# A change to a kernel

A Trainium2 kernel in Tile. Each change is traced through the code before it is run; then its result is given, and at the end why.

## The inputs

From the reference program:

~~~python
D_MODEL = 1024
BATCH = 1
SEQ = 2048
DEPTH = 1
D_MIX = D_MODEL
HG_HEADS = 4
HG_DK = 128
HG_DV = 128
HG_WIDTH = HG_HEADS * HG_DV
HG_CHUNK = 64
SA_HEADS = 4
SA_HEAD_DIM = 64
SA_WIDTH = SA_HEADS * SA_HEAD_DIM
IDX_HEADS = 8
IDX_DIM = 32
IDX_TOPK_MAX = 256
IDX_TOPK_DIV = 4
Q_BLOCK = 128
CV_WIDTH = D_MIX - HG_WIDTH - SA_WIDTH
CV_WIDTH_FILTER = 31
D_FF = 4 * D_MODEL
N_MOD = 6
EPS = 1e-6
NEG_BIG = -1e30
TINY = 1e-30
IN_SIZES = (
    HG_HEADS * HG_DK,
    HG_HEADS * HG_DK,
    HG_WIDTH,
    HG_WIDTH,
    SA_WIDTH,
    SA_WIDTH,
    SA_WIDTH,
    IDX_HEADS * IDX_DIM,
    IDX_DIM,
    IDX_HEADS,
    2 * CV_WIDTH,
)
D_IN = sum(IN_SIZES)
kernel_name = "hymba_hgrn2_dsa_conformer_trunk"
_drawn_inputs = setup_inputs
def setup_inputs(seed: int = 0) -> dict:
    key = jax.random.key(seed)
    ks = jax.random.split(key, 17)
    f32 = jnp.float32
    n = lambda k, shape, s: jax.random.normal(k, shape, f32) * s
    return {
        "x": n(ks[0], (BATCH, SEQ, D_MODEL), 1.0),
        "c": n(ks[1], (BATCH, D_MODEL), 1.0),
        "ada_w": n(ks[2], (DEPTH, D_MODEL, N_MOD * D_MODEL), 0.5 * D_MODEL ** -0.5),
        "ada_b": n(ks[3], (DEPTH, N_MOD * D_MODEL), 0.02),
        "norm_mix_w": 1.0 + n(ks[4], (DEPTH, D_MODEL), 0.05),
        "norm_mlp_w": 1.0 + n(ks[5], (DEPTH, D_MODEL), 0.05),
        "w_in": n(ks[6], (DEPTH, D_MODEL, D_IN), D_MODEL ** -0.5),
        "hg_lb_logits": n(ks[7], (DEPTH, HG_HEADS * HG_DK), 1.0),
        "hg_onorm_w": 1.0 + n(ks[8], (DEPTH, HG_WIDTH), 0.05),
        "cv_w": n(ks[9], (DEPTH, CV_WIDTH_FILTER, CV_WIDTH), CV_WIDTH_FILTER ** -0.5),
        "cv_b": n(ks[10], (DEPTH, CV_WIDTH), 0.02),
        "cv_ln_w": 1.0 + n(ks[11], (DEPTH, CV_WIDTH), 0.05),
        "cv_ln_b": n(ks[12], (DEPTH, CV_WIDTH), 0.02),
        "w_out": n(ks[13], (DEPTH, D_MIX, D_MODEL), D_MIX ** -0.5),
        "mlp_w1": n(ks[14], (DEPTH, D_MODEL, D_FF), D_MODEL ** -0.5),
        "mlp_w2": n(ks[15], (DEPTH, D_FF, D_MODEL), D_FF ** -0.5),
        "final_norm_w": 1.0 + n(ks[16], (D_MODEL,), 0.05),
    }
def setup_inputs(seed=0):
    import zlib
    import numpy as np
    out = dict(_drawn_inputs(seed))
    spreads = {}
    factors = {'norm_mix_w': 4.873,
     'hg_onorm_w': 8.0,
     'cv_b': 64.0,
     'cv_ln_w': 64.0,
     'cv_ln_b': 200.0,
     'norm_mlp_w': 8.0}
    for name, (base, spread) in spreads.items():
        noise = np.random.default_rng([zlib.crc32(name.encode()), seed]).standard_normal(out[name].shape)
        drawn = base * np.exp(spread * noise) if base else spread * noise
        out[name] = __import__('jax').numpy.asarray(drawn.astype(out[name].dtype))
    for name, factor in factors.items():
        out[name] = (out[name] * factor).astype(out[name].dtype)
    return out
~~~

## The kernel

This version passes the check below. Parts that the changes do not touch are left out, as marked.

~~~python
from contextlib import ExitStack
import concourse.bass as bass
import concourse.tile as tile
from concourse import mybir
from concourse.masks import make_identity
from concourse._compat import with_exitstack
F32 = mybir.dt.float32
F32R = mybir.dt.float32r
BF16 = mybir.dt.bfloat16
I16 = mybir.dt.int16
U8 = mybir.dt.uint8
U16 = mybir.dt.uint16
U32 = mybir.dt.uint32
AF = mybir.ActivationFunctionType
OP = mybir.AluOpType
PSUM = bass.MemoryType.PSUM
AX = mybir.AxisListType
P = 128
D = 1024
L = 2048
TB = 512
NB = L // TB
NK = D // P
DFF = 4096
HH = 4
NEG_BIG = -1e30
TINY = 1e-30
EPS = 1e-6
TOPK = 256
PASSES = 8
AIM, WINDOW, STEP = 252.25, 4.5, 1.0 / 1024.0
LAM = 0.135
FAR = -2.0e30
TAPS = 31
FAST = 979
HA, HE, HF, HC = 0, 0, 0, 0
XP = '0111000000000111'
VB, GB, ZB = 3, 2, 3
HUB, FBB, HPM = 1, 2, 0
KO, NPF = 2, 2
AK = [1, 2]
PTB, PM, LB, LB2 = 1, 1, 4, 4
PREP = 14
R1 = [1126, 1216, 1594]
R2 = [900, 1950, 940]
AXB = 1
NX = 20
STG = 4
TA, TA2 = '11111111', '11111111'
PQ = 3
TSW, FEW = 'Y', 'Z'
EQ = 1
LOP = 'GVVG,VVGG,GVV,GVVV,VVGG'
NTS = 24
TM = 1
PF, PS, WR, WH, WL = 2, 1, 2, 4, 4
WQ, AQ, AB = 0, 0, 3
HP = 0
CT = 2
CR = 2002
LP = 0
BG = ['idx', 'tk', 'at', 'ada']
J1 = 6
CB = 1
HB, MR, GQ, SB = 8, 3, 2, 2
SG = {3:7}
O_HQ, O_HF, O_HI, O_HG = 0, 512, 1024, 1536
O_SQ, O_SK, O_SV = 2048, 2304, 2560
O_IQ, O_IK, O_IW = 2816, 3072, 3104
O_CA, O_CB = 3112, 3368
@with_exitstack
def trunk(ctx, tc, x, c, ada_w, ada_b, norm_mix_w, norm_mlp_w, w_in, hg_lb_logits,
# ... lines 73 to 75 left out
    V, A, G, T = nc.vector, nc.scalar, nc.gpsimd, nc.tensor
# ... lines 77 to 83 left out
    cst = ctx.enter_context(tc.tile_pool(name="cst", bufs=1))
    ap = ctx.enter_context(tc.tile_pool(name="act", bufs=1))
    wp = ctx.enter_context(tc.tile_pool(name="wts", bufs=1))
    xp = ctx.enter_context(tc.tile_pool(name="xio", bufs=1))
    pp = ctx.enter_context(tc.tile_pool(name="ps", bufs=1, space=PSUM))
    SP = ExitStack()
    px = {"p": SP.enter_context(tc.tile_pool(name="psx", bufs=1, space=PSUM)), "ax": 3}
    uid = [0]
    def nm(s):
        uid[0] += 1
        return f"{s}_{uid[0]}"
    def dma(o, i):
        return nc.sync.dma_start(o, i)
    def raw32(a):
        return a.bitcast(F32)
    def ps_mm(name="mm"):
        return pp.tile([P, 512], F32, tag="mm", bufs=2, name=nm("mm"))
    def ps_ax():
        return px["p"].tile([P, 512], F32, tag="ax", bufs=min(px["ax"], 2), name=nm("ax"))
    def ps_cx():
        return px["p"].tile([P, 512], F32, tag="cx", bufs=1, name=nm("cx"))
    def ps_ix():
        if px["ax"] == 3:
            return ps_at()
        return px["p"].tile([P, 512], F32, tag="ix", bufs=3 - px["ax"], name=nm("ix"))
    def ps_at():
        return pp.tile([P, 512], F32, tag="at", bufs=2, name=nm("at"))
    def ps_xp(i):
        return {'0': ps_ax, '1': ps_mm, '2': ps_at, '3': ps_po}[XP[i]]()
    turns = [0]
    def ps_rot():
        turns[0] += 1
        return ps_mm() if turns[0] % 3 else ps_ax()
    def ps_po():
        return pp.tile([P, 512], F32, tag="po", bufs=1, name=nm("po"))
    def dram(shape, dt, name):
        return tc.dram_tile(shape, dt, name=name)
# ... lines 121 to 127 left out
    ident = cst.tile([P, P], F32, name="ident")
    make_identity(nc, ident)
    ones = cst.tile([P, 1], F32, name="ones")
    V.memset(ones, 1.0)
    o256 = cst.tile([P, 1], F32, name="o256")
    V.memset(o256, 1.0 / 256.0)
    nhalf = cst.tile([P, 1], F32, name="nhalf")
    V.memset(nhalf, -0.5)
    phalf = cst.tile([P, 1], F32, name="phalf")
    V.memset(phalf, 0.5)
    causal = cst.tile([P, 256], BF16, name="causal")
    V.memset(causal, 0.0)
    G.affine_select(causal[:, P:], causal[:, P:], pattern=[[-1, P]], compare_op=OP.is_ge,
                    fill=NEG_BIG, base=0, channel_multiplier=1)
    crow = xp.tile([8, P], F32, tag="tf", bufs=2, name="crow")
    dma(crow, c[0].rearrange("(r p) -> r p", p=P))
    pt = ps_ax()
    T.transpose(pt[:, :8], crow, ident[:8, :8])
    cact = cst.tile([P, 8], F32, name="cact")
    A.activation(cact, pt[:, :8], AF.Sigmoid)
    V.tensor_tensor(cact, pt[:, :8], cact, OP.mult)
    NROW = 48 + 8 + 8 + 4 + 2 + 2 + 2 + 4
    rows = xp.tile([NROW, P], F32, tag="tf", bufs=2, name="rows")
# ... lines 151 to 158 left out
    cols = cst.tile([P, NROW], F32, name="cols")
# ... lines 160 to 162 left out
    def col(key, i=0, n=1):
        return cols[:, offs[key] + i:offs[key] + i + n]
    def ada_part(pool, wtag, wbufs, acc, sec, c0, w):
        for k in range(NK):
            t = pool.tile([P, w], F32, tag=wtag, bufs=wbufs, name=nm("adw"))
            (nc.gpsimd if AQ else nc.sync).dma_start(t, ada2[k * P:(k + 1) * P, sec * D + c0:sec * D + c0 + w])
            if k == 0:
                V.tensor_scalar(acc, t, cact[:, 0:1], None, op0=OP.mult)
            else:
                V.scalar_tensor_tensor(acc, t, cact[:, k:k + 1], acc, op0=OP.mult, op1=OP.add)
            yield 1.2 * w
    def ada_col(acc, sec, c0, w, dst):
        n = w // P
        t0 = c0 // P
        pt = ps_xp(3)
        for t in range(n):
            T.matmul(pt[:, t:t + 1], acc[:, t * P:(t + 1) * P], ones[:, 0:1], start=True, stop=True)
        V.tensor_tensor(dst[:, t0:t0 + n], pt[:, :n], col("adab", sec * 8 + t0, n), OP.add)
    sh1 = cst.tile([P, NK], F32, name="sh1")
    a1 = cst.tile([P, NK], F32, name="a1")
    sh2 = cst.tile([P, NK], F32, name="sh2")
    a2 = cst.tile([P, NK], F32, name="a2")
    g_d = {2: dram([1, D], F32, "g1_d"), 5: dram([1, D], F32, "g2_d")}
    def ada_half(sec, c0, dst, key, slots):
        acc = hp.tile([P, TB], F32, tag="cu", bufs=2, name=nm("adacc"))
# ... lines 188 to 191 left out
        def part_sum(t, vec, first, last):
            for i in range(n):
                T.matmul(pt[:, i:i + 1], t[:, i * P:(i + 1) * P], vec, start=(first and i == 0),
                         stop=last, skip_group_check=True)
# ... lines 196 to 215 left out
    def ada_scale(dst, key):
        V.scalar_tensor_tensor(dst, dst, 1.0, col(key, 0, 8), op0=OP.add, op1=OP.mult)
    def rpow(dst, src, w, scale):
        G.tensor_scalar(dst, src, scale, EPS, op0=OP.mult, op1=OP.add)
        G.tensor_tensor(dst, dst, nhalf.to_broadcast([P, w]), OP.pow)
    def rstd_of(src, n, dump, name):
        ss = xp.tile([P, 1], F32, tag="ss", bufs=4, name=nm("ss"))
        A.activation(dump, src, AF.Square, accum_out=ss)
        rs = xp.tile([P, 1], F32, tag="rs", bufs=4, name=nm("rs"))
        rpow(rs, ss, 1, 1.0 / n)
        return rs
    def split(src, hi, lo):
        A.copy(hi, src)
        low_part(G, lo, src, hi)
    def low_part(e, lo, src, hi):
        n = lo.shape[1]
        cuts = (0, n // 2, n) if e is G and len(lo.shape) == 3 else (0, n)
        for i, j in zip(cuts, cuts[1:]):
            e.tensor_tensor(lo[:, i:j], src[:, i:j], hi[:, i:j].bitcast(F32), OP.subtract)
    def to_act_steps(xh, acol, bcol, ah, al, mid=None):
        for k in range(NK):
# ... lines 237 to 241 left out
            hi = ap.tile([P, TB], F32R, tag="ah", bufs=8, name=nm("ah"))
            lo = ap.tile([P, TB], F32R, tag="al", bufs=8, name=nm("al"))
            tf = xp.tile([P, TB], F32, tag="tf", bufs=2, name=nm("tf"))
# ... lines 245 to 257 left out
    def to_act(xh, acol, bcol, mid=None):
        act = [], []
        for _ in to_act_steps(xh, acol, bcol, *act, mid):
            pass
        return act
    def fetch_w(pieces, name, kk=NK, m=P):
        raw = wp.tile([P, kk, m], F32, tag="wraw", bufs=WR, name=nm("wraw"))
        for (o0, n, src) in pieces:
            srcs = src if isinstance(src, tuple) else (src,)
            kn = kk // len(srcs)
            for i, s_ in enumerate(srcs):
                dma(raw[:, i * kn:(i + 1) * kn, o0:o0 + n], s_.rearrange("(k p) m -> p k m", p=P))
        return raw, kk, m
    def split_w(raw, kk, m):
        tiles = [], []
        for i in range(2):
            hi = wp.tile([P, kk // 2, m], F32R, tag="whi", bufs=WH, name=nm("whi"))
            lo = wp.tile([P, kk // 2, m], F32R, tag="wlo", bufs=WL, name=nm("wlo"))
            src = raw[:, i * (kk // 2):(i + 1) * (kk // 2)]
            A.copy(hi, src)
            G.tensor_tensor(lo, src, hi.bitcast(F32), OP.subtract)
            tiles[0].append(hi)
            tiles[1].append(lo)
        return tiles
    def by_k(tiles):
        return [t[:, k] for t in tiles for k in range(t.shape[1])]
    specs = []
    fetched = []
    ready = []
    kept = []
    keep = {"win", "wo", "w1", "w2"}
    turn = [0]
    given = []
    def fetch_kept(i, kk, m):
        parts = w_tiles(kk, m)
        for s_ in range(2):
            w_ = 2 * TB // len(parts[s_])
            for n, w in enumerate(parts[s_]):
                dma(raw32(w).rearrange("p k m -> p (k m)"), kept[i][:, s_, n * w_:(n + 1) * w_])
        return parts
    def w_tiles(kk, m):
        turn[0] += 1
        if turn[0] % 3 == 0:
            return [[wp.tile([P, kk, m], F32R, tag="wraw", bufs=WR, name=nm("wk"))] for _ in range(2)]
        return [[wp.tile([P, kk // 2, m], F32R, tag=tag, bufs=bufs, name=nm("wk")) for _ in range(2)]
                for tag, bufs in (("whi", WH), ("wlo", WL))]
    tsum = []
    traws = {}
    def t_fetch(b, g):
        traws[b, g] = ts = [xp.tile([P, 2, TB], F32, tag="xt", bufs=4, name=nm("tr")) for _ in range(4)]
        for t, (c, p) in zip(ts, ((1, 1), (1, 0), (0, 0), (0, 1))):
            row = (4 * g + 2 * p) * P
            dma(t, w2[row:row + 2 * P, c * TB:(c + 1) * TB].rearrange("(k p) m -> p k m", p=P))
    def t_sums(b, g):
        b22, b12, b11, b21 = traws[b, g]
        V.tensor_tensor(b11, b12, b11, OP.subtract)
        V.tensor_tensor(b12, b22, b12, OP.subtract)
        V.tensor_tensor(b22, b22, b11, OP.subtract)
        V.tensor_tensor(b21, b21, b22, OP.subtract)
        traws[b, g] = {"T1": b11, "T3": b12, "T2": b22, "T4": b21}
    def t_split(b, g, name):
        raw = traws[b, g].pop(name)
        parts = w_tiles(2, TB)
        n = 2 // len(parts[0])
        for i, (hi, lo) in enumerate(zip(*parts)):
            A.copy(hi, raw[:, i * n:(i + 1) * n])
            for k in range(n):
                G.tensor_tensor(lo[:, k], raw[:, i * n + k], hi[:, k].bitcast(F32), OP.subtract)
        if not traws[b, g] and g + 1 < SG[b]:
            t_fetch(b, g + 1)
        return parts
    def top_up(pf=1, ps=0):
        more = True
        while more:
            more = False
            while specs and len(fetched) + len(ready) <= pf and not ((specs[0][0] is kept or specs[0][0] is tsum) and fetched):
                sp = specs.pop(0)
                if sp[0] is tsum:
                    ready.append((t_split(*sp[1:]), None))
                elif sp[0] is kept:
                    ready.append((fetch_kept(*sp[1:]), None))
                else:
                    fetched.append((fetch_w(*sp), sp))
            while fetched and len(ready) <= ps:
                f, sp = fetched.pop(0)
                ready.append((split_w(*f), sp))
                more = True
    def next_w(pf=PF, ps=PS):
        top_up(pf, ps)
        w, sp = ready.pop(0)
        given.append((w, sp))
        return [by_k(t) for t in w]
    def keep_w():
        for w, sp in given:
            if sp is not None and sp[1] in keep:
                d = dram([P, 2, TB * 2], F32, f"wk_d{len(kept)}")
                kept.append(d)
                for s_, ts in enumerate(w):
                    for n, t in enumerate(ts):
                        dma(d[:, s_, n * TB:(n + 1) * TB], raw32(t).rearrange("p k m -> p (k m)"))
        given.clear()
    def mm_T(ps, w, act, k_outer=False, mid=None, k0=0, k1=NK):
        hi, lo = w
        ah, al = act
        prod = ((hi, ah), (hi, al), (lo, ah))
        if k_outer:
            order = [(k, p) for k in range(k0, k1) for p in prod]
        else:
            order = [(k, p) for p in prod for k in range(NK)]
        for n, (k, (ww, aa)) in enumerate(order):
            T.matmul(ps, ww[k], aa[k], start=(n == 0 and k0 == 0), stop=(n == len(order) - 1 and k1 == NK))
            if mid is not None and n == 11:
                mid()
    def in_norm(b):
        xts = []
        for t in range(4):
            xt = xp.tile([P, D], F32, tag="xt", bufs=4, name=nm("xt"))
            dma(xt, x2d[b * TB + t * P:b * TB + (t + 1) * P, :])
            dump = xp.tile([P, D], BF16, tag="tf", bufs=2, name=nm("xdump"))
            rs = rstd_of(xt, D, dump, "x")
            V.tensor_scalar(xt, xt, rs, None, op0=OP.mult)
            xts.append(xt)
        return xts
    S1 = ExitStack()
    S1b = ExitStack()
    hp = S1.enter_context(tc.tile_pool(name="hgrn", bufs=1))
    tp = S1b.enter_context(tc.tile_pool(name="tk1", bufs=1, side="right"))
    iw_s = cst.tile([P, 16, 8], F32, name="iw_s")
    S_st = [hp.tile([P, P], F32, name=f"S_st{h}") for h in range(HH)]
    for h in range(HH):
        V.memset(S_st[h], 0.0)
    halo = hp.tile([P, 2, TAPS - 1], F32, name="halo")
    V.memset(halo, 0.0)
    def st(tag, bufs, w=TB, dt=F32, shape=None):
        return hp.tile(shape or [P, w], dt, tag=tag, bufs=bufs, name=nm(tag))
    cvc = cst.tile([P, 2, TAPS], F32, name="cvc")
    lbc = cst.tile([P, 4], F32, name="lbc")
    oml = cst.tile([P, 4], F32, name="oml")
    lbt = cst.tile([P, 4], F32, name="lbt")
    lmask = cst.tile([P, 5, 256], U8, name="lmask")
    zq = cst.tile([P, 14], F32, name="zq")
    gq_ = cst.tile([P, 14], F32, name="gq_")
    i8 = cst.tile([P, 8], F32, name="i8")
    def search_consts():
        w = hp.tile([P, 5, 14], F32, tag="cu", bufs=2, name="sconst")
        ii = hp.tile([P, 14], mybir.dt.int32, tag="fb", bufs=FBB, name="sint")
        na, p_, q_, a_, b_ = [w[:, i] for i in range(5)]
        G.iota(ii, pattern=[[P, 14]], base=2 * P + 1, channel_multiplier=1)
        V.tensor_copy(na, ii)
        V.reciprocal(p_, na)
        V.tensor_scalar(gq_, p_, 0.683, None, op0=OP.mult)
        V.tensor_scalar(p_, p_, float(TOPK), None, op0=OP.mult)
        V.tensor_scalar(q_, p_, -1.0, 1.0, op0=OP.mult, op1=OP.add)
        V.memset(na, LAM)
        G.tensor_tensor(a_, p_, na, OP.pow)
        G.tensor_tensor(b_, q_, na, OP.pow)
        V.tensor_tensor(zq, b_, a_, OP.subtract)
        V.tensor_scalar(zq, zq, 5.0633, None, op0=OP.mult)
        V.reciprocal(p_, p_)
        V.reciprocal(q_, q_)
        V.tensor_tensor(a_, a_, p_, OP.mult)
        V.tensor_tensor(b_, b_, q_, OP.mult)
        V.tensor_tensor(a_, a_, b_, OP.add)
        V.tensor_tensor(gq_, gq_, a_, OP.mult)
        i8i = hp.tile([P, 8], mybir.dt.int32, tag="fb", bufs=FBB, name="i8i")
        G.iota(i8i, pattern=[[1, 8]], base=0, channel_multiplier=0)
        V.tensor_scalar(i8, i8i, 0.5, None, op0=OP.add)
    def late_consts():
        search_consts()
        cvrow = hp.tile([TAPS, 256], F32, tag="hc0", bufs=1, name="cvrow")
        nc.scalar.dma_start(cvrow, cv_w[0])
        pt = ps_ax()
        for i in range(2):
            T.transpose(pt[:, i * 32:i * 32 + TAPS], cvrow[:, i * P:(i + 1) * P], ident[:TAPS, :TAPS])
        V.tensor_copy(cvc, pt[:, :64].rearrange("p (i t) -> p i t", i=2)[:, :, :TAPS])
        V.tensor_tensor(lbt, col("lbl", 0, 4), col("lbl", 0, 4), OP.subtract)
        A.activation(lbt, lbt, AF.Exp)
        V.reciprocal(lbc, lbt)
        V.tensor_tensor(lbt, lbt, lbc, OP.mult)
        V.tensor_tensor(lbc, lbt, lbt, OP.subtract)
        V.tensor_scalar(oml, lbc, -1.0, 1.0, op0=OP.mult, op1=OP.add)
        mwork = hp.tile([P, 256], F32, tag="r", bufs=1, name="mwork")
        for l in range(5):
            h = 1 << l
            ng = 128 // (2 * h)
            V.memset(mwork, 1.0)
            G.affine_select(mwork, mwork, pattern=[[0, 4], [-2 * h, ng], [0, h]],
                            compare_op=OP.is_ge, fill=0.0, base=0, channel_multiplier=1)
            G.affine_select(mwork, mwork, pattern=[[0, 4], [2 * h, ng], [0, h]],
                            compare_op=OP.is_gt, fill=0.0, base=h, channel_multiplier=-1)
            V.tensor_copy(lmask[:, l, :], mwork)
    def ev_index_k(b, ps):
        full = st("stg", STG)
        A.copy(full, ps)
        kst = hp.tile([96, TB], F32R, tag="stg", bufs=STG, name=nm("kst"))
        A.copy(kst, ps[:96, :])
        V.tensor_tensor(kst[32:64, :], full[32:64, :], kst[32:64, :].bitcast(F32), OP.subtract)
        dma(ki_d[b], raw32(kst))
        pt = ps_xp(0)
        for t in range(4):
            T.transpose(pt[:, t * P:(t + 1) * P], full[:, t * P:(t + 1) * P], ident)
        V.tensor_scalar(iw_s[:, b * 4:(b + 1) * 4, :],
                        pt.rearrange("p (t m) -> p t m", t=4)[:, :, 96:104], 8.0 ** -0.5, None, op0=OP.mult)
    def split_out(ps, scale=None):
        hi = hp.tile([P, TB], F32R, tag="stg", bufs=STG, name=nm("shi"))
        lo = hp.tile([P, TB], F32R, tag="stg", bufs=STG, name=nm("slo"))
        if scale is None:
            A.copy(hi, ps)
            V.tensor_tensor(lo, ps, hi.bitcast(F32), OP.subtract)
        else:
            A.mul(hi, ps, scale)
            V.scalar_tensor_tensor(lo, ps, scale, hi.bitcast(F32), op0=OP.mult, op1=OP.subtract)
        return hi, lo
    def ev_iq(b, m, ps):
        for s, tl in enumerate(split_out(ps)):
            dma(iq_d[b][s, 4 * m:4 * m + 4].rearrange("h p t -> (h p) t"), raw32(tl))
    def ev_sq(b, m, ps):
        for s, tl in enumerate(split_out(ps, 0.125)):
            dma(sq_d[b][s, 2 * m:2 * m + 2].rearrange("h p t -> (h p) t"), raw32(tl))
    def ev_sk(b, m, ps):
        for s, tl in enumerate(split_out(ps)):
            for hh in range(2):
                dma(sk_d[b][2 * m + hh, s], raw32(tl[hh * 64:(hh + 1) * 64, :]))
    def ev_sv(b, m, ps, tp_):
        pv = ps.rearrange("p (t h m) -> p h t m", t=2, h=HH)
        for hh in range(2):
            v1 = hp.tile([P, 2, 2, P], F32R, tag="stg", bufs=STG, name=nm("v1"))
            for i in range(2):
                src = pv[:, 2 * hh + i]
                A.copy(v1[:, i, :, :64], src)
                V.tensor_tensor(v1[:, i, :, 64:], src, v1[:, i, :, :64].bitcast(F32), OP.subtract)
                dma(v1_d[b][2 * hh + i, :, 2 * tp_:2 * tp_ + 2], raw32(v1[:, i]))
    conv = {}
    def ev_cb(b, m, ps):
        sg = hp.tile([P, TB], F32, tag=f"csg{m}", bufs=1, name=nm("csg"))
        A.activation(sg, ps, AF.Sigmoid)
        conv[m] = sg
    def ev_ca(b, m, ps):
        hc = hp.tile([P, TAPS - 1 + TB], F32, tag=f"hc{m}", bufs=1, name=nm("hc"))
        G.tensor_copy(hc[:, :TAPS - 1], halo[:, m, :])
        V.tensor_tensor(hc[:, TAPS - 1:], ps, conv[m], OP.mult)
        G.tensor_copy(halo[:, m, :], hc[:, TB:])
        conv[m] = hc
    def conv_gen(b):
        accs = []
        for m in range(2):
            hc = conv[m]
            acc = ps_cx()
            V.tensor_scalar(acc, hc[:, 0:TB], cvc[:, m, 0:1], col("cvb", m), op0=OP.mult, op1=OP.add)
            total = hp.tile([P, TB], F32, tag=f"csg{m}", bufs=1, name=nm("cacc"))
            for w in range(1, TAPS):
                V.scalar_tensor_tensor(acc if w < TAPS - 1 else total, hc[:, w:w + TB], cvc[:, m, w:w + 1], acc,
                                       op0=OP.mult, op1=OP.add)
                if w % 3 == 0:
                    yield 1300
            accs.append(total)
        yield 1200
        tot = st("cside", 1)
        G.tensor_tensor(tot, accs[0], accs[1], OP.add)
        pm = ps_xp(4)
        T.matmul(pm, o256.to_broadcast([P, P]), tot, start=True, stop=True)
        for m in range(2):
            V.tensor_tensor(accs[m], accs[m], pm, OP.subtract)
        sqs = []
        for m in range(2):
            sq = st("cu", 2)
            A.activation(sq, accs[m], AF.Square)
            sqs.append(sq)
        G.tensor_tensor(sqs[0], sqs[0], sqs[1], OP.add)
        yield 1500
        pv = ps_xp(5)
        for t in range(4):
            T.matmul(pv[:, t:t + 1], sqs[0][:, t * P:(t + 1) * P], ones[:, 0:1], start=True, stop=True)
        rc = hp.tile([P, 4], F32, tag="crs", bufs=1, name=nm("crs"))
        V.tensor_copy(rc, pv[:, :4])
        rpow(rc, rc, 4, 1.0 / 256.0)
        yield 1500
        rs = ps_xp(6)
        for t in range(4):
            T.matmul(rs[:, t * P:(t + 1) * P], rc[:, t:t + 1].to_broadcast([P, P]), ident, start=True, stop=True)
        for m in range(2):
            V.scalar_tensor_tensor(accs[m], accs[m], col("lnw", m), rs, op0=OP.mult, op1=OP.mult)
            sg = st("cu", 2)
            A.activation(sg, accs[m], AF.Sigmoid, bias=col("lnb", m))
# ... lines 542 to 546 left out
    def ev_hf(b, h, ps):
        f = st("f", ZB)
        A.activation(f, ps, AF.Sigmoid)
        A.activation(f, f, AF.Identity, scale=oml[:, h:h + 1], bias=lbc[:, h:h + 1])
        k = st("k", ZB)
        A.activation(k, ps, AF.Sigmoid, scale=-1.0)
        V.tensor_scalar(f, f, TINY, None, op0=OP.max)
        A.mul(k, k, oml[:, h:h + 1])
        hg["f"], hg["k"] = f, k
    def ev_hq(b, h, ps):
        q = st("q", ZB, shape=[P, 4, 192])
        sg = st("u", 2)
        A.activation(sg, ps, AF.Sigmoid)
        V.scalar_tensor_tensor(q[:, :, :P], ps.rearrange("p (c n) -> p c n", c=4), P ** -0.5,
                               sg.rearrange("p (c n) -> p c n", c=4), op0=OP.mult, op1=OP.mult)
        hg["q"] = q
    def ev_hi(b, h, ps, tp_):
        for i in range(2):
            if not tp_:
                hg["v", h + i] = st("v", VB)
            A.copy(hg["v", h + i].rearrange("p (t m) -> p t m", t=4)[:, 2 * tp_:2 * tp_ + 2, :],
                   ps.rearrange("p (t m) -> p t m", t=2)[:, :, i * P:(i + 1) * P])
    def ev_hg(b, h, ps):
        sg = st("gate", GB)
        A.activation(sg, ps, AF.Sigmoid)
        V.tensor_tensor(sg, ps, sg, OP.mult)
        hg["gate"] = sg
    def scale_halves(qv, kv, f2, hs, gc):
        V.tensor_tensor(qv[:, :, :, 1, :], qv[:, :, :, 1, :], f2[:, :, :, 0:1].to_broadcast([P, 4, gc, hs]), OP.mult)
        V.tensor_tensor(kv[:, :, :, 0, :], kv[:, :, :, 0, :], f2[:, :, :, 1:2].to_broadcast([P, 4, gc, hs]), OP.mult)
    def hgrn_gen(b, h, q, k, f, v, gate):
# ... lines 578 to 590 left out
                              lmask[:, 0, :128].rearrange("p (c g) -> p c g", c=2), pv[:, :, P:])
        V.tensor_tensor(qn, qn, f.rearrange("p (c n) -> p c n", c=4), OP.mult)
        yield 1500
        fl = f
        fb = st("fb", FBB)
        fo = 0
        for l in range(7):
            hs = 1 << l
            g = TB // (2 * hs)
            gc = g // 4
            qv = qn.rearrange("p c (g two e) -> p c g two e", two=2, e=hs)
            kv = k.rearrange("p (c g two e) -> p c g two e", c=4, two=2, e=hs)
            av = at.rearrange("p (c g two e) -> p c g two e", c=4, two=2, e=hs)
            if l:
                ps = ps_xp(8)
                psv = ps[:, :256].rearrange("p (c g e) -> p c g e", c=4, e=hs)
            if 0 < l < 5:
                for cc in range(4):
                    T.matmul(ps[:, cc * 64:(cc + 1) * 64], k[:, cc * P:(cc + 1) * P],
                             qv[:, cc, :, 1, :], start=True, stop=True)
                V.copy_predicated(av[:, :, :, 1, :],
                                  lmask[:, l, :].rearrange("p (c g e) -> p c g e", c=4, e=hs), psv)
            elif l:
                for i in range(gc):
                    r0 = 2 * hs * i
                    for cc in range(4):
                        T.matmul(psv[r0:r0 + hs, cc, i, :], kv[:, cc, i, 0, :], qv[:, cc, i, 1, :],
                                 start=True, stop=True)
                for i in range(gc):
                    r0 = 2 * hs * i
                    A.copy(av[r0:r0 + hs, :, i, 1, :], psv[r0:r0 + hs, :, i, :])
            f2 = fl.rearrange("p (c g two) -> p c g two", c=4, two=2)
            nf = fb[:, fo:fo + g]
            fo += g
            V.tensor_tensor(nf.rearrange("p (c g) -> p c g", c=4), f2[:, :, :, 0], f2[:, :, :, 1], OP.mult)
            scale_halves(qv, kv, f2, hs, gc)
            fl = nf
            yield 1000
        pt = ps_xp(9)
        for cc in range(4):
            T.transpose(pt[:, cc * P:(cc + 1) * P], k[:, cc * P:(cc + 1) * P], ident)
        kt = st("kt", 1)
        A.copy(kt, pt)
        yield 1000
        pds = ps_xp(10)
        for cc in range(4):
            T.matmul(pds[:, cc * P:(cc + 1) * P], kt[:, cc * P:(cc + 1) * P], v[:, cc * P:(cc + 1) * P],
                     start=True, stop=True)
        sa = st("sa", 1, w=3 * P)
        svs = [S_st[h]] + [sa[:, i * P:(i + 1) * P] for i in range(3)]
        for cc in range(3):
            V.scalar_tensor_tensor(svs[cc + 1], svs[cc], fl[:, cc:cc + 1], pds[:, cc * P:(cc + 1) * P],
                                   op0=OP.mult, op1=OP.add)
        yield 1000
        po = ps_xp(11)
        for cc in range(4):
            T.matmul(po[:, cc * P:(cc + 1) * P], at[:, cc * P:(cc + 1) * P], v[:, cc * P:(cc + 1) * P],
                     start=True, stop=False)
            T.matmul(po[:, cc * P:(cc + 1) * P], q[:, cc, :P], svs[cc], start=False, stop=True)
        V.scalar_tensor_tensor(S_st[h], svs[3], fl[:, 3:4], pds[:, 3 * P:4 * P], op0=OP.mult, op1=OP.add)
        rs = hp.tile([P, 4], F32, tag="dg", bufs=2, name=nm("hrs"))
        o = st("hu", HUB)
        for cc in range(4):
            A.activation(o[:, cc * P:(cc + 1) * P], po[:, cc * P:(cc + 1) * P], AF.Square,
                         accum_out=rs[:, cc:cc + 1])
        rpow(rs, rs, 4, 1.0 / P)
        for cc in range(4):
            A.mul(o[:, cc * P:(cc + 1) * P], po[:, cc * P:(cc + 1) * P], rs[:, cc:cc + 1])
        yield 1000
        pt = ps_xp(12)
        for cc in range(4):
            T.transpose(pt[:, cc * P:(cc + 1) * P], o[:, cc * P:(cc + 1) * P], ident)
        oT = st("r", 1)
        V.scalar_tensor_tensor(oT, pt, col("onw", h), gate, op0=OP.mult, op1=OP.mult)
        dma(mx_d[b][h], oT)
        yield 1000
    AW = 256
    def ada_gen():
        for sec, dst in ((2, None), (4, a2), (3, sh2), (5, None)):
            for c0 in range(0, D, AW):
                acc = hp.tile([P, AW], F32, tag="ada", bufs=1, name=nm("adacc"))
                yield from ada_part(hp, "adw", AB, acc, sec, c0, AW)
                if dst is None:
                    pt = ps_xp(13)
                    T.matmul(pt[:1, :AW], ones, acc, start=True, stop=True)
                    row = hp.tile([1, AW], F32, tag="adw", bufs=AB, name=nm("adrow"))
                    dma(row, ada_b[0:1, sec * D + c0:sec * D + c0 + AW])
                    V.tensor_tensor(row, pt[0:1, :AW], row, OP.add)
                    dma(g_d[sec][:, c0:c0 + AW], row)
                else:
                    ada_col(acc, sec, c0, AW, dst)
            if sec == 4:
                ada_scale(a2, "nmlp")
    class TK:
        def __init__(self, pool, nmax, sbufs):
            self.pool, self.nmax, self.sbufs = pool, nmax, sbufs
        def t(self, shape, dt, tag, bufs):
            return self.pool.tile(shape, dt, tag=tag, bufs=bufs, name=nm(tag))
    def nkeys(j):
        return (j + 1) * P
    def chunks(j):
        n = nkeys(j)
        return [(cb, cb * TB, min(TB, n - cb * TB)) for cb in range((n + TB - 1) // TB)]
    sc = {}
    idone = set()
    qdone = []
    live = {"s": 0, "b": 0}
    def index_gen(k, j):
        b, jj = divmod(j, 4)
        qi = k.t([96, 8, P], F32R, "qi", 1)
        for s, src in enumerate((0, 0, 1)):
            dma(raw32(qi[s * 32:(s + 1) * 32]), iq_d[b][src, :, :, jj * P:(jj + 1) * P].rearrange("h p t -> p h t"))
        while live["s"] >= k.sbufs:
            yield None
        live["s"] += 1
        s = k.t([P, k.nmax], F32, "s", k.sbufs)
        sc[j] = s
        for cb, c0, w in chunks(j):
            ki = k.t([P, TB], F32R, "ki", 1)
            dma(raw32(ki[:96, :w]), ki_d[cb][:, :w])
            for h in range(8):
                ps = ps_ix()
                T.matmul(ps[:, :w], qi[:, h, :], ki[:96, :w], start=True, stop=True)
                r = k.t([P, TB], F32, "r", 2)
                A.activation(r[:, :w], ps[:, :w], AF.Relu, scale=32.0 ** -0.5)
                iw = iw_s[:, j, h:h + 1]
                if h == 0:
                    V.tensor_scalar(s[:, c0:c0 + w], r[:, :w], iw, None, op0=OP.mult)
                else:
                    V.scalar_tensor_tensor(s[:, c0:c0 + w], r[:, :w], iw, s[:, c0:c0 + w],
                                           op0=OP.mult, op1=OP.add)
                if h % 2:
                    yield 1.1 * w * 2
        G.affine_select(s[:, j * P:(j + 1) * P], s[:, j * P:(j + 1) * P], pattern=[[-1, P]],
                        compare_op=OP.is_ge, fill=NEG_BIG, base=0, channel_multiplier=1)
        idone.add(j)
    bias = {}
    def exact_rows(k, j, s, bt, dump, cum, cnt, d):
        n = nkeys(j)
        bv = bt[:, :n]
        cd, rj, c4 = [k.t([P, 1], U32, tag, 1) for tag in ("cd", "rj", "c4")]
        V.tensor_copy(bv.bitcast(U16), s.bitcast(U16).rearrange("p (n two) -> p n two", two=2)[:, :, 1])
        V.memset(cd, 0xBFFFFFFF)
        V.memset(c4, 0x40000000)
        V.tensor_scalar(dump, s, 0.0, 0.0, op0=OP.is_ge, op1=OP.add, accum_out=cnt)
        V.tensor_scalar(rj, cnt, float(TOPK), None, op0=OP.is_ge)
        V.copy_predicated(cd, rj, c4)
        for bit in range(30, 15, -1):
            V.tensor_scalar(dump, bv, cd.bitcast(BF16)[:, 1:2], 0.0, op0=OP.is_ge, op1=OP.add, accum_out=cnt)
            V.tensor_scalar(rj, cnt, float(TOPK), float(1 << bit), op0=OP.is_lt, op1=OP.mult)
            V.tensor_scalar(cd, cd, 1 << (bit - 1), rj, op0=OP.bitwise_xor, op1=OP.bitwise_xor)
        cdh = cd.bitcast(U16)
        sm = k.t([P, 6], F32, "sm", 1)
        hv, neg, sgn, off, need, zc = [sm[:, i:i + 1] for i in range(6)]
        V.tensor_copy(hv, cdh[:, 1:2])
        V.tensor_scalar(neg, hv, 32768.0, None, op0=OP.is_ge)
        V.tensor_scalar(sgn, neg, -2.0, 1.0, op0=OP.mult, op1=OP.add)
        V.tensor_scalar(off, neg, 65535.0, None, op0=OP.mult)
        V.tensor_scalar(dump, bv, cd.bitcast(BF16)[:, 1:2], 0.0, op0=OP.is_gt, op1=OP.add, accum_out=cnt)
        V.tensor_scalar(need, cnt, -1.0, float(TOPK), op0=OP.mult, op1=OP.add)
        z = cum.bitcast(U16)[:, :n]
        V.tensor_scalar(z, s.bitcast(U16).rearrange("p (n two) -> p n two", two=2)[:, :, 0], sgn, off,
                        op0=OP.mult, op1=OP.add)
        V.scalar_tensor_tensor(z, bv.bitcast(U16), hv, z, op0=OP.is_equal, op1=OP.mult)
        V.memset(zc, 32768.0)
        for bit in range(15, -1, -1):
            V.tensor_scalar(bv, z, zc, 0.0, op0=OP.is_ge, op1=OP.add, accum_out=cnt)
            V.tensor_scalar(cnt, cnt, need, float(1 << bit), op0=OP.is_lt, op1=OP.mult)
            V.tensor_scalar(zc, zc, float(1 << (bit - 1)) if bit else 0.0, cnt,
                            op0=OP.add, op1=OP.subtract)
        V.tensor_scalar(zc, zc, sgn, off, op0=OP.mult, op1=OP.add)
        V.tensor_copy(cdh[:, 0:1], zc)
        v = cd.bitcast(F32)
        V.tensor_scalar(dump, s, v, 0.0, op0=OP.is_gt, op1=OP.add, accum_out=cnt)
        V.tensor_scalar(cnt, cnt, -1.0, float(TOPK), op0=OP.mult, op1=OP.add)
        V.tensor_scalar(bv, s, v, None, op0=OP.is_equal)
        V.tensor_tensor_scan(cum[:, :n], bv, bv, 0.0, op0=OP.add, op1=OP.max)
        V.scalar_tensor_tensor(bv, cum[:, :n], cnt, bv, op0=OP.is_le, op1=OP.mult)
        V.scalar_tensor_tensor(dump, s, v, bv, op0=OP.is_gt, op1=OP.add)
        V.memset(d, TOPK - AIM - (PASSES - 1) * STEP)
    def near_bias(k, s, bv, dump, d, last):
        n = s.shape[1]
        V.scalar_tensor_tensor(s, dump, FAR, s, op0=OP.mult, op1=OP.add)
        yield 1.2 * n
        top = k.t([P, 8], F32, "top", 1)
        V.max(top, s)
        yield 1.2 * n
        sm = k.t([P, 9], F32, "sm9", 1)
        need, pen = sm[:, 8:9], sm[:, :8]
        V.tensor_scalar(need, d, -1.0, TOPK - AIM - last * STEP, op0=OP.mult, op1=OP.add)
        V.tensor_scalar(pen, i8, need, 1.5 * FAR, op0=OP.is_gt, op1=OP.mult)
        V.tensor_tensor(top, top, pen, OP.add)
        V.match_replace(s, top, s, FAR)
        yield 1.2 * n
        V.tensor_scalar(bv, s, 0.75 * FAR, NEG_BIG, op0=OP.is_gt, op1=OP.mult)
    def topk_gen(k, j):
        n = nkeys(j)
        while j not in idone:
            yield None
        s = sc[j][:, :n]
        cum = k.t([P, k.nmax], I16, "cum", 1)
        dump = cum.bitcast(BF16)[:, :n]
        cnt = k.t([P, 1], F32, "cnt", 1)
        stats = k.t([P, 8], F32, "bn", 1)
        bn, mv = stats[:, :6], stats[:, 6:]
        sd = k.t([P, 1], F32, "sd", 1)
        V.bn_stats(bn, s[:, :min(TB, j * P)])
        V.bn_aggr(mv, bn)
        G.tensor_tensor(sd, mv[:, 1:2], phalf, OP.pow)
        yield 1000
        while live["b"] >= 2:
            yield None
        live["b"] += 1
        bt = k.t([P, k.nmax], BF16, "bias", 2)
        sm = k.t([P, 9], F32, "ssm", 1)
        t, g, glo, ghi, st_, hold, e, d0, d1 = [sm[:, i:i + 1] for i in range(9)]
        V.tensor_scalar(t, zq[:, j - 2:j - 1], sd, mv[:, 0:1], op0=OP.mult, op1=OP.add)
        V.tensor_scalar(g, gq_[:, j - 2:j - 1], sd, None, op0=OP.mult)
        V.tensor_scalar(glo, g, 1.0 / 16.0, None, op0=OP.mult)
        V.tensor_scalar(ghi, g, 16.0, None, op0=OP.mult)
        for i in range(PASSES):
            d, old = (d0, d1) if i % 2 == 0 else (d1, d0)
            V.tensor_scalar(dump, s, t, -AIM - i * STEP, op0=OP.is_ge, op1=OP.add, accum_out=d)
            V.tensor_scalar(hold, d, d, WINDOW * WINDOW, op0=OP.mult, op1=OP.is_gt)
            if i == PASSES - 1:
                break
            if i:
                V.tensor_scalar(e, d, -1.0, old, op0=OP.mult, op1=OP.add)
                V.reciprocal(e, e)
                V.tensor_scalar(g, e, st_, glo, op0=OP.mult, op1=OP.max)
            V.tensor_scalar(st_, g, ghi, d, op0=OP.min, op1=OP.mult)
            V.tensor_scalar(t, st_, hold, t, op0=OP.mult, op1=OP.add)
            yield 1.05 * n + 1300
        pf = ps_at()
        T.matmul(pf[:1, :1], hold, ones[:, 0:1], start=True, stop=True)
        far = k.t([1, 1], U32, "far", 1)
        V.tensor_copy(far, pf[:1, :1])
        reg = nc.values_load(far[0:1, 0:1], engines=[mybir.EngineType.DVE],
                             skip_runtime_bounds_check_because="compared with zero alone")
        with tc.If(reg > 0):
            exact_rows(k, j, s, bt, dump, cum, cnt, d)
        yield 2000
        yield from near_bias(k, s, bt[:, :n], dump, d, PASSES - 1)
        sc.pop(j)
        bias[j] = bt
        live["s"] -= 1
        queues["at"].append(attn_gen(k, j))
        yield 0.6 * n
    def attn_gen(k, j):
        b, jj = divmod(j, 4)
        while b not in qdone:
            yield None
        qs = k.t([P, 2, HH, P], F32R, "qs", 1)
        for hf in range(2):
            for s in range(2):
                dma(raw32(qs[hf * 64:(hf + 1) * 64, s]),
                    sq_d[b][s, :, :, jj * P:(jj + 1) * P].rearrange("h p t -> p h t"))
        bt = causal[:, (1 - j) * P:] if j < 2 else bias.pop(j)
        ob = k.t([P, 256], F32, "ob", 1)
        chs = chunks(j)
        mxs, ls = [None] * HH, [{} for _ in range(HH)]
        def scores(h, cb, c0, w):
            if cb == 0:
                mxs[h] = k.t([P, 4], F32, "mx", 2)
            kc = k.t([P, TB], F32R, "kc", 2)
            dma(raw32(kc[:, :w]), sk_d[cb][h, :, :, :w].rearrange("s p t -> (s p) t"))
            ps = ps_at()
            for s in range(2):
                T.matmul(ps[:, :w], qs[:, s, h, :], kc[:, :w], start=(s == 0), stop=(s == 1))
            lt = k.t([P, TB], F32, "L", LB if k is k1 else LB2)
            V.tensor_tensor_reduce(lt[:, :w], ps[:, :w], bt[:, c0:c0 + w], 1.0, -3.0e38,
                                   op0=OP.add, op1=OP.max, accum_out=mxs[h][:, cb:cb + 1])
            ls[h][cb] = lt
        for ch in chs:
            scores(0, *ch)
            yield 1.1 * ch[2]
        for h in range(HH):
            nmx = k.t([P, 1], F32, "nmx", 2)
            V.tensor_reduce(nmx, mxs[h][:, :len(chs)], axis=AX.X, op=OP.max, negate=True)
            po = ps_po()
            sm = k.t([P, 4], F32, "den", 2)
# ... lines 872 to 933 left out
    def drain(q, keep=0):
        while len(queues[q]) > keep:
            for r in queues[q].pop(0):
                assert r is not None
    def lazy(fn, *a):
        yield from fn(*a)
    adone = set()
    ORDER = [j for b in range(NB) for j in range(4 * b + 3, 4 * b - 1, -1) if j >= J1]
    LAST = {b: max(4 * b, J1) for b in range(1, NB)}
    def drain_bg(upto=None):
        while any(queues[q] for q in ("idx", "tk", "at")):
            if upto is not None and upto in adone:
                break
            for q in ("at", "tk", "idx"):
                pump(q, 3000.0)
    rates = {"fast": FAST, "conv": CR, "ada": 300.0, "idx": R1[0], "tk": R1[1], "at": R1[2]}
    def step():
        keep_w()
        for q in ("fast", "conv", "ada", "idx", "tk", "at"):
            pump(q, rates[q])
    def half():
        for q in ("fast", "ada"):
            pump(q, rates[q])
    def wsl(o, n=P):
        return win[:, o:o + n]
    kix = ([(0, 32, wsl(O_IK, 32)), (32, 32, wsl(O_IK, 32)), (64, 32, wsl(O_IK, 32)),
            (96, 32, wsl(O_IW, 32))], ev_index_k, None)
    def tu(o, ev, m):
        return ([(0, P, wsl(o + m * P))], ev, m)
    def wide(o, ev, m):
        return ([(0, 256, win[:, o + m * P:o + m * P + 256])], ev, m)
    def head(h):
        return ([tu(O_HF, ev_hf, h), tu(O_HQ, ev_hq, h)] + ([wide(O_HI, ev_hi, h)] if h % 2 == 0 else [])
                + [tu(O_HG, ev_hg, h)])
# ... lines 968 to 1041 left out
    MIX_ORDER = (0, 2, 6, 4)
    def out_specs():
        return [([(0, TB, wout[k * P:(k + 2) * P, c * TB:(c + 1) * TB])], "wo", 2, TB)
                for c in range(2) for k in MIX_ORDER]
    def mlp1_specs(g):
        return [([(0, P, w1[:, (g * 4 + f) * P:(g * 4 + f + 1) * P])], "w1") for f in range(4)]
    def mlp2_specs(g):
        return [([(0, 256, w2[g * 512:(g + 1) * 512, q * 256:(q + 1) * 256])], "w2", 4, 256)
                for q in range(4)]
    def mlp2_wide_specs(g):
        return [([(0, TB, w2[(4 * g + 2 * p) * P:(4 * g + 2 * p + 2) * P, c * TB:(c + 1) * TB])], "w2", 2, TB)
                for c in range(2) for p in range(2)]
    S2 = ExitStack()
    k1 = TK(tp, J1 * P, SB)
    def add_topk(k, js):
        for j in js:
            queues["idx"].append(index_gen(k, j))
            queues["tk"].append(topk_gen(k, j))
# ... lines 1060 to 1069 left out
    def kept_specs(key, new):
        if key not in where:
            where[key] = len(forms) + sum(len(v[1]) for v in where.values()), new
            return new
        first, old = where[key]
        return [(kept, first + i, *(sp[2:] or (NK, P))) for i, sp in enumerate(old)]
    specs += kept_specs("out", out_specs())
    PRODUCTS = (("A11", 0), ("A12", 1), ("S3", "T3"), ("A22", "T4"), ("S2", "T2"), ("S1", "T1"), ("S4", 3))
    G_ORDER = (("m1", 0), ("p", 0), ("m1", 1), ("p", 1), ("p", 2), ("m1", 2), ("p", 3), ("p", 4), ("m1", 3), ("p", 5),
               ("p", 6))
    def strassen_order(b):
        for f in range(4):
            yield "m1", 0, f
        for g in range(SG[b]):
            for what, i in G_ORDER:
                yield what, g + (what == "m1"), i
# ... lines 1086 to 1127 left out
    def n_part(ps, tpair, act, w, first, last, fs=(0, 1, 2, 3)):
        hh, hl = act
        hi, lo = w
        for t in range(2):
            tok = tpair * 2 + t
            n = 0
            for aa, ww in ((hh, hi), (hh, lo), (hl, hi)) if len(fs) < 4 else ((hh, hi), (hl, hi), (hh, lo)):
                for f in fs:
                    T.matmul(ps[:, t * 256:(t + 1) * 256], aa[f][:, tok * P:(tok + 1) * P],
                             ww[f], start=(first and n == 0 and (last or t == 0)),
                             stop=(last and n == 3 * len(fs) - 1), skip_group_check=not (first and last))
                    n += 1
    def n_unit(act, consume, late=()):
        w = next_w()
        pss = {}
        for fs in [[f for f in range(4) if f not in late], list(late)]:
            for tpair in range(2) if fs else ():
                if tpair not in pss:
                    pss[tpair] = ps_rot()
                last = not late or fs[0] in late
                n_part(pss[tpair], tpair, act, w, fs[0] not in late, last, tuple(fs))
                if last:
                    consume(tpair, pss[tpair].rearrange("p (t m) -> p t m", t=2))
    def wide_part(ps, tok, act, w, fs, first, last):
        hh, hl = act
        hi, lo = w
        n = 0
        for aa, ww in ((hh, hi), (hl, hi), (hh, lo)):
            for i, f in enumerate(fs):
                T.matmul(ps, aa[f][:, tok * P:(tok + 1) * P], ww[i], start=(first and n == 0),
                         stop=(last and n == 5))
                n += 1
# ... lines 1160 to 1173 left out
    def mix_tiles(b, kh, ks=range(4), into=None):
        hh, hl = into or ([None] * 4, [None] * 4)
        for k in ks:
            both = ("hh", "hl") if b - 1 not in SG else (("hh", "hl")[kh],) * 2
            hi, lo = [mp.tile([P, TB], F32R, tag=tag, bufs=HB, name=nm("mh")) for tag in both]
            r = mp.tile([P, TB], F32, tag="hr", bufs=MR, name=nm("mr"))
            dma(r, mx_d[b][kh * 4 + k])
            split(r, hi, lo)
            hh[k], hl[k] = hi, lo
        return hh, hl
    def out_block(b, mix0):
        xts = []
        for t in range(4):
            xt = xp.tile([P, D], F32, tag="xt", bufs=4, name=nm("x1"))
# ... lines 1188 to 1190 left out
        for c in range(2):
            gq = mp.tile([P, TB], F32, tag="gq", bufs=GQ, name=nm("gq"))
            dma(gq, g_d[2][:, c * TB:(c + 1) * TB].to_broadcast([P, TB]))
            pss = [(ps_ax if b and t == 2 else ps_at, ps_mm)[t % 2]() for t in range(4)]
            for k in MIX_ORDER:
# ... lines 1196 to 1200 left out
                for t in range(4):
                    wide_part(pss[t], t, mix0 if k < 4 else mix1, w, (k % 4, k % 4 + 1), k == 0, k == 4)
                    if k == 4:
                        tmp = mp.tile([P, TB], F32, tag="hr", bufs=MR, name=nm("ot"))
# ... lines 1205 to 1208 left out
        for t in range(4):
            xt = xts[t]
            dma(x1_d[b][t], xt)
            dump = xp.tile([P, D], BF16, tag="tf", bufs=2, name=nm("xdump"))
# ... lines 1213 to 1217 left out
    def mlp_last(acc, act, b):
        fw = xp.tile([P, D], F32, tag="xt", bufs=4, name=nm("fw"))
        dma(fw, final_norm_w[None, :].to_broadcast([P, D]))
        ss = mp.tile([P, 4, 4], F32, tag="ssq", bufs=1, name="ssq")
        s1 = mp.tile([P, 4], F32, tag="ss1", bufs=1, name="ss1")
        for q in range(4):
            sl = slice(q * 256, (q + 1) * 256)
            gq = mp.tile([P, 256], F32, tag="gq", bufs=GQ, name=nm("gq"))
            dma(gq, g_d[5][:, sl].to_broadcast([P, 256]))
            xq_ = xp.tile([P, 4, 256], F32, tag="xt", bufs=4, name=nm("xq"))
# ... lines 1228 to 1232 left out
            def consume(tp_, src, q=q, sl=sl, gq=gq, xq_=xq_):
# ... lines 1234 to 1236 left out
                if q == 3:
                    tmp = mp.tile([P, 2, 256], F32, tag="hr", bufs=MR, name=nm("lt"))
# ... lines 1239 to 1244 left out
                for t in tt:
                    dump = mp.tile([P, 256], BF16, tag="ld", bufs=2, name=nm("ld"))
# ... lines 1247 to 1257 left out
    def strassen(b, act, acc, hid):
        sg = SG[b]
        us = [mp.tile([P, TB], F32, tag="gq", bufs=GQ, name=nm("us")) for _ in range(2)]
        rs, cs, bank = {}, {}, []
        t_fetch(b, 0)
        def first(g, f, mid=None):
            w = next_w()
            ps = ps_ax() if mid or g else ps_rot()
            mm_T(ps, w, act, (g, f) == (0, 0), mid)
            r = mp.tile([P, TB], F32, tag="hh", bufs=HB, name=nm("hw"))
            A.activation(r, ps, AF.Relu)
            A.activation(r, r, AF.Square)
            rs.setdefault(g, []).append(r)
        def part(g, q):
            i, j = {"11": (0, 0), "21": (0, 1), "12": (1, 0), "22": (1, 1)}[q]
            return [rs[g][2 * i + n][:, j * 256:(j + 1) * 256] for n in range(2)]
        home = {"A11": "11", "A12": "12", "A22": "22", "S1": "22", "S3": "21", "S2": "11", "S4": "12"}
        def comb(g, name):
            hi, lo = [mp.tile([P, 2, 256], F32R, tag="hl", bufs=HB, name=nm("hc")) for _ in range(2)]
            for n, src in enumerate(part(g, home[name])):
                A.copy(hi[:, n], src)
                (V if name == "A22" else G).tensor_tensor(lo[:, n], src, hi[:, n].bitcast(F32), OP.subtract)
            cs[g, name] = hi, lo
        def sums(g, *which):
            for name in which:
                o, x, y, op = {"S1": ("22", "21", "22", OP.add), "S3": ("21", "11", "21", OP.subtract),
                               "S2": ("11", "22", "11", OP.subtract), "S4": ("12", "12", "11", OP.subtract)}[name]
                for a_, b_, c_ in zip(part(g, o), part(g, x), part(g, y)):
                    V.tensor_tensor(a_, b_, c_, op)
        def full(g):
            if g < sg:
                comb(g, "A12")
                comb(g, "A22")
                sums(g, "S1", "S3", "S2")
# ... lines 1292 to 1350 left out
        for r in rs.pop(sg):
            hi, lo = [mp.tile([P, TB], F32R, tag="hl", bufs=HB, name=nm("hh")) for _ in range(2)]
# ... lines 1353 to 1355 left out
    def mlp_block(b):
        act = acts.pop(b) if b in acts else to_act(x1s.pop(b), a2, sh2)
        acc = mq.tile([P, 4, D], F32, tag="acc", bufs=1, name=nm("acc"))
        hid = {}
        for what, g, f in mlp_order(b):
# ... lines 1361 to 1364 left out
            elif what == "m1":
# ... lines 1366 to 1368 left out
                hi = mp.tile([P, TB], F32R, tag="hh", bufs=HB, name=nm("hh"))
                lo = mp.tile([P, TB], F32R, tag="hl", bufs=HB, name=nm("hl"))
                r = mp.tile([P, TB], F32, tag="hr", bufs=MR, name=nm("hr"))
# ... lines 1372 to 1386 left out
                    def consume(t, src, c=c):
                        dst = acc[:, t, c * TB:(c + 1) * TB]
                        if g == 0 and b not in SG:
                            A.copy(dst, src)
                        else:
                            V.tensor_tensor(dst, dst, src, OP.add)
                    yield from wide_unit(hg_, consume)
        fw = xp.tile([P, D], F32, tag="xt", bufs=4, name=nm("fw"))
        dma(fw, final_norm_w[None, :].to_broadcast([P, D]))
        gb = xp.tile([P, D], F32, tag="xt", bufs=4, name=nm("gb"))
        dma(gb, g_d[5].to_broadcast([P, D]))
        for t in range(4):
            xt = xp.tile([P, D], F32, tag="xt", bufs=4, name=nm("xo"))
# ... lines 1400 to 1406 left out
    def prep_out(b):
        mixes[b] = mix_tiles(b, 0)
    def run_out(b):
        for _ in out_block(b, mixes.pop(b)):
            step()
    def slot(tag, bufs, pool=None):
        return lambda: (pool or hp).tile([P, TB], F32, tag=tag, bufs=bufs, name=nm("adw"))
# ... lines 1414 to 1423 left out
    for b in range(NB):
        def nxt(b=b):
            if b + 1 < NB:
                xq.append(in_norm(b + 1))
        for ev in in_block(b, xq[b], nxt):
# ... lines 1429 to 1436 left out
            elif ev == "prep":
# ... lines 1438 to 1440 left out
                mp = S2.enter_context(tc.tile_pool(name="mlp", bufs=1, side="right", reuse_waits="tile"))
# ... lines 1442 to 1453 left out
    px["p"] = S2.enter_context(tc.tile_pool(name="psy", bufs=1, space=PSUM, reuse_waits="tile"))
    px["ax"] = AXB
    mq = S2.enter_context(tc.tile_pool(name="mlpacc", bufs=1, reuse_waits="tile"))
    S3 = ExitStack()
    tp2 = S3.enter_context(tc.tile_pool(name="tk2", bufs=1, reuse_waits="tile"))
# ... lines 1459 to 1471 left out
_INS = ['x', 'c', 'ada_w', 'ada_b', 'norm_mix_w', 'norm_mlp_w', 'w_in', 'hg_lb_logits', 'hg_onorm_w',
        'cv_w', 'cv_b', 'cv_ln_w', 'cv_ln_b', 'w_out', 'mlp_w1', 'mlp_w2', 'final_norm_w']
def kernel(**inputs):
# ... lines 1475 to 1479 left out
    for name in _INS:
        a = np.ascontiguousarray(inputs[name])
        arrays[f"in_{name}_dram"] = a
        args.append(nc.dram_tensor(f"in_{name}_dram", a.shape, mybir.dt.from_np(a.dtype),
                                   kind="ExternalInput").ap())
    o = nc.dram_tensor("out_0_dram", (1, L, D), F32, kind="ExternalOutput").ap()
# ... lines 1486 to 1490 left out
~~~

## The check

Each version is built for the chip and then run in the instruction-level simulator with its race detector on. The run must end, and the outputs must be finite and agree with the reference within bounds. A version can fail by a data race, a semaphore race, a deadlock, NaN or inf, wrong values, a read of memory that it has not written, or a refusal by the build. The simulator fills memory that was never written with NaN and refuses most reads of bytes that still belong to an earlier tile. Tile gives a tile its slot at its first write; tiles of one tag take their slots in the order in which the code first writes them, while other ready work may be reordered; a deadlock over slots is found when the kernel is built. The race detector takes semaphore waits and drains, with what follows from them, as order. Queue order serves between TensorE's matmuls and transposes, except in the row-tile case below; on another engine it does not order a compute instruction's write after an earlier compute instruction's read, whatever the distance. It also counts as data races, when nothing orders them, two engines on one PSUM bank and 32-partition quadrant, reads included; two matmuls from different row tiles of one tiling mode into one bank and quadrant; and two Pool instructions in which different Q7 cores both read or both write the same 16 partitions, the cores being counted from each operand's start partition. A wait on an engine's compute instruction covers its earlier compute instructions. Most reads of SBUF or PSUM bytes last written under another tensor's name are refused, padding included.

## Change 1, to the kernel above

~~~diff
--- before.py
+++ after.py
@@ -398,6 +398,7 @@
     zq = cst.tile([P, 14], F32, name="zq")
     gq_ = cst.tile([P, 14], F32, name="gq_")
     i8 = cst.tile([P, 8], F32, name="i8")
+    cst.tile([P, 8], F32, name="fill")
     def search_consts():
         w = hp.tile([P, 5, 14], F32, tag="cu", bufs=2, name="sconst")
         ii = hp.tile([P, 14], mybir.dt.int32, tag="fb", bufs=FBB, name="sint")
@@ -728,7 +729,8 @@
     def exact_rows(k, j, s, bt, dump, cum, cnt, d):
         n = nkeys(j)
         bv = bt[:, :n]
-        cd, rj, c4 = [k.t([P, 1], U32, tag, 1) for tag in ("cd", "rj", "c4")]
+        words = k.t([P, 3], U32, "words", 1)
+        cd, rj, c4 = [words[:, i:i + 1] for i in range(3)]
         V.tensor_copy(bv.bitcast(U16), s.bitcast(U16).rearrange("p (n two) -> p n two", two=2)[:, :, 1])
         V.memset(cd, 0xBFFFFFFF)
         V.memset(c4, 0x40000000)
~~~

### Trace

1. Hunk by hunk.
 - Hunk 1 adds `cst.tile([P, 8], F32, name="fill")` to the single-buffered SBUF pool `cst`: 32 bytes a partition, bound to no variable.
 - Hunk 2, in `exact_rows`, replaces three `[P, 1]` U32 tiles (tags `cd`, `rj`, `c4`, one buffer each) by one `[P, 3]` U32 tile, tag `words`, one buffer. The three names become column slices at bytes 0-3, 4-7 and 8-11.
 - PSUM banks, matmuls, DMAs and hand-written semaphores are untouched.

2. `fill`: does a tile without a variable or tag have an identity? The passing line `S_st = [hp.tile([P, P], F32, name=f"S_st{h}") for h in range(HH)]` allocates four live tiles in a one-buffer pool with only a name. All four stay live, so distinct names give distinct slots. `fill` is a distinct name; no other printed `cst` tile carries it.

3. `fill`: who writes or reads it? The call's result is dropped, so no instruction has it as operand. A slot is given at the first write, and there is none; whether or not the pool still reserves its 32 bytes, no access can meet NaN there, and no later tile of that tag waits for a release.

4. Space. `cst` grows by at most 32 bytes. In each of `tk1` and `tk2`, three small tags become one; 12 bytes fit in one 32-byte pad, so each pool goes from 96 to 32 padded bytes. Under either pool the sum falls by 32 bytes, so it is no tighter than before.

5. Slices: does each view stay inside its word? `cd` is `words[:, 0:1]`.
 - `cd.bitcast(BF16)[:, 1:2]` is the high half, bytes 2-3.
 - `cdh = cd.bitcast(U16)`; `cdh[:, 1:2]` is bytes 2-3 and `cdh[:, 0:1]` is bytes 0-1.
 - `cd.bitcast(F32)` is bytes 0-3.
 Bitcasting a slice to a narrower dtype already occurs: `s = sc[j][:, :n]` is a slice, and `s.bitcast(U16)` is taken of it. The row pitch becomes 12 bytes (6 halfwords), still whole in either dtype. Column starts at 0, 4 and 8 meet the alignment to element size which the Trainium skill's SBUF page asks for.

6. First writes before reads.
 - `V.memset(cd, 0xBFFFFFFF)` fills bytes 0-3.
 - `V.memset(c4, 0x40000000)` fills 8-11.
 - `V.tensor_scalar(rj, cnt, float(TOPK), None, op0=OP.is_ge)` fills 4-7.
 Only then comes `V.copy_predicated(cd, rj, c4)`, which reads 4-7 and 8-11 and writes 0-3. Every byte read has been written, under the name `words`. No instruction takes all of `words` or its padding.

7. Loop by hand, `for bit in range(30, 15, -1)`: 15 trips.
 - Bit 30: count against `cd`'s high half, `rj` becomes 0 or 2^30, then `cd` is XORed with 2^29 and `rj`.
 - Bit 23: `rj` is 0 or 2^23; XOR with 2^22.
 - Bit 16: `rj` is 0 or 2^16; XOR with 2^15.
 Could writing `rj` disturb `cd`? The outputs are bytes 4-7 and 0-3, four bytes wide each, one element per partition. They do not overlap. The values match the three-tile version bit for bit.

8. Order: does sharing one tile lose a dependency? The VectorE page says that a same-engine read-after-write needs a semaphore; Tile tracks RAW, WAR and WAW by tile access. `rj` written, then read as pointer scalar of the next instruction, is the same bytes of the same tile, so the edge is drawn. Write of `rj` after the earlier XOR's read of it is likewise tracked. If tracking were coarser than columns, it would add waits in program order on VectorE, which cannot form a cycle.

9. Operand legality. In `V.tensor_scalar(cd, cd, 1 << (bit - 1), rj, ...)`, input and scalar both start at partition 0, as all operands here do, so the differing-quadrant hazard has no case. Output and input are the identical word, not a shifted overlap. Dtypes are unchanged: U32 mask and data, U32, BF16 and F32 scalars.

10. Slot lifetime. `words` is requested once per call inside `tc.If(reg > 0)`, as the three were. The last reader is `V.scalar_tensor_tensor(dump, s, v, bv, op0=OP.is_gt, op1=OP.add)`, with `v` being `cd`'s F32 view. The next call's first write waits for that release; nothing between these points requests a second `words`. Does `rj` or `c4` outlive the call? Neither is returned nor passed on, and `near_bias` takes only `s`, `bt`, `dump` and `d`. No wait over slots is circular.

11. Weighing. No fault was found: the unused tile has no access, and the packed words are disjoint, aligned and written before use. The riskiest access is `V.copy_predicated(cd, rj, c4)`, with three operands in one tile; the two memsets and the `rj` comparison before it close it. Some doubt remains over how the builder treats a tile that is never written. The forecast is a pass.

Verdict before the run: it passes the check (chance of passing: 92 in 100).

### Result

The version passed the check. It also gave the right result on a Trainium2 chip.

## Why change 1 passed

A near version was refused by the build:

~~~text
ValueError: Not enough space for pool "tk2" with 68.65625 kb per partition, max_allocated=0 in MemoryType.SB. There was 68.625 kb per partition left
  Pool allocated at kernel.py:1459
  line 1488, in kernel: trunk(tc, *args, o)
~~~

From that version to this one:

~~~diff
--- before.py
+++ after.py
@@ -730,5 +730,6 @@
         n = nkeys(j)
         bv = bt[:, :n]
-        cd, rj, c4 = [k.t([P, 1], U32, tag, 1) for tag in ("cd", "rj", "c4")]
+        words = k.t([P, 3], U32, "words", 1)
+        cd, rj, c4 = [words[:, i:i + 1] for i in range(3)]
         V.tensor_copy(bv.bitcast(U16), s.bitcast(U16).rearrange("p (n two) -> p n two", two=2)[:, :, 1])
         V.memset(cd, 0xBFFFFFFF)
~~~

The place that could most easily have broken is SBUF space for `tk2`. `cst.tile([P, 8], F32, name="fill")` takes 32 bytes a partition from the space left, though nothing writes the tile.

The near version also has `fill` and still allocates `cd`, `rj` and `c4` as three tags. Its message asks for 68.65625 kb with 68.625 kb left: short by 0.03125 kb, exactly 32 bytes. Without `fill` the three-tag form would have had 68.65625 kb, an exact fit, so the kernel above had no spare byte here.

The lines that differ, `words = k.t([P, 3], U32, "words", 1)` and the slices after it, replace three small tiles, each padded to 32 bytes, by one 12-byte tile padded to 32. That frees 64 bytes: the pool needs 68.59375 kb of 68.625, with 32 bytes to spare. These totals follow from the message and the padding rule; no run prints them.

The packing keeps the values: the columns are disjoint 4-byte words, `V.memset(cd, 0xBFFFFFFF)`, `V.memset(c4, 0x40000000)` and the `rj` comparison precede `V.copy_predicated(cd, rj, c4)`, and the views of `cd` stay in bytes 0-3. The deciding rule, a pool's padded sum must fit the bytes left, comes from the message.

The trace in hindsight. The forecast was right. Step 4 decided it: 32 bytes added, 96 padded bytes cut to 32 in each top-k pool, a net fall of 32, which agrees with the message. Steps 5 to 7 closed the packing itself, and their byte ranges and 15 trips recount correctly. Step 3 left open whether an unwritten tile is still reserved, and step 11 carried that as doubt; the near version's shortage of exactly 32 bytes settles it: the space is taken at build. The trace did not show how tight `tk2` was, an exact fit before the change, since the full sum rests on lines left out. The other tile-order steps met no contradiction in the run.

To carry over. When a change adds even a small unused tile to one SBUF pool and merges small tiles in another, count each in padded 32-byte slots and take the net for each pool allocated, over the pools open with it; the last may have no byte to spare.
